# A change to a kernel

A Trainium2 kernel in raw Bass. Each change is traced through the code before it is run; then its result is given, and at the end why.

## The inputs

From the reference program:

~~~python
D_MODEL = 1024
BATCH = 1
SEQ = 512
DEPTH = 2
GRID_W = 64
CTX_LEN = 256
HEAD_DIM = 64
MIX_HEADS = D_MODEL // HEAD_DIM
A_Q_HEADS = MIX_HEADS // 2
A_KV_HEADS = A_Q_HEADS // 4
B_Q_HEADS = MIX_HEADS - A_Q_HEADS
B_KV_HEADS = B_Q_HEADS // 4
WINDOW = 128
BLOCK = 128
NA_ROWS = 8
NA_COLS = 16
NA_QCOLS = 16
NA_KCOLS = NA_QCOLS + NA_COLS
C_HEADS = D_MODEL // (2 * HEAD_DIM)
C_V_DIM = 2 * HEAD_DIM
D_FF = 4 * D_MODEL
ROPE_THETA = 10000.0
EPS = 1e-6
A_QW = A_Q_HEADS * HEAD_DIM
A_KVW = A_KV_HEADS * HEAD_DIM
B_QW = B_Q_HEADS * HEAD_DIM
B_KVW = B_KV_HEADS * HEAD_DIM
EVEN_WIDTHS = (A_QW, A_KVW, A_KVW, B_QW, B_KVW, B_KVW)
EVEN_IN = A_QW + 2 * A_KVW + B_QW + 2 * B_KVW
EVEN_OUT = A_QW + B_QW
C_QKW = C_HEADS * 2 * HEAD_DIM
C_VW = C_HEADS * C_V_DIM
ODD_IN = 2 * C_QKW + C_VW
CONV_CH = D_MODEL // 4
CONV_WIDTH = 31
ATT_WIDTH = 3 * D_MODEL // 8
N_ATT_HEADS = ATT_WIDTH // HEAD_DIM
DILATION_PAIRS = ((128, 1), (512, 4), (2048, 16))
ATT_BLOCK = 128
N_MOD = 6
def setup_inputs(seed=0):
    out = dict(first_inputs(seed))
    for name, value in second_inputs(seed + 1).items():
        if name != "x":
            out[name + "_2"] = value
    return out
def setup_inputs(seed=0):
    import zlib
    import numpy as np
    out = dict(_drawn_inputs(seed))
    spreads = {}
    factors = {'norm1_g': 5.637,
     'a_sink': 8.0,
     'b_rpb': 8.0,
     'lam_q1': 8.0,
     'lam_k1': 3.196,
     'lam_q2': 3.333,
     'subln_g': 6.189,
     'norm1_w_2': 3.652,
     'conv_a_b_2': 8.0,
     'ln_a_w_2': 21.166,
     'ln_a_b_2': 52.612,
     'lb_gamma_2': 5.688,
     'rec_norm_w_2': 6.145,
     'norm2_w_2': 6.507}
    for name, (base, spread) in spreads.items():
        noise = np.random.default_rng([zlib.crc32(name.encode()), seed]).standard_normal(out[name].shape)
        drawn = base * np.exp(spread * noise) if base else spread * noise
        out[name] = jnp.asarray(drawn.astype(out[name].dtype))
    for name, factor in factors.items():
        out[name] = (out[name] * factor).astype(out[name].dtype)
    return out
~~~

## The kernel

This version passes the check below. Parts that the changes do not touch are left out, as marked.

~~~python
import math
from contextlib import ExitStack
import numpy as np
import concourse.bass as bass
from concourse import mybir
F32 = mybir.dt.float32
I32 = mybir.dt.int32
ALU = mybir.AluOpType
ACT = mybir.ActivationFunctionType
AX_X = mybir.AxisListType.X
P = 128
D = 1024
KT = D // P
S = 512
C = 256
T = S + C
# ... lines 17 to 30 left out
RING = 4
ARENA_F = 27200 + 300
ARING = 4
# ... lines 34 to 38 left out
    def __init__(self, form, weight, chunks, by, role, index, source="h", cols=None, extra=None, squared=False):
        self.form, self.weight, self.by, self.role, self.index = form, weight, by, role, index
# ... lines 41 to 55 left out
def plan():
    phases = []
    def add(kind, layer, groups=(), **more):
# ... lines 59 to 61 left out
    add("ada", 0)
    for layer in range(2):
        add("norm", layer, stats(), which=1, cols=T)
        if layer == 0:
            g = [Group("feat", "even_in", full(nb), "act", "rope_q", nb, cols=T) for nb in range(4)]
            g += [Group("feat", "even_in", full(4), "act", "rope_k", 0, cols=T)]
            g += [Group("tok", "even_in", full(5), "act", "va", 0)]
            g += [Group("feat", "even_in", full(6 + nb), "dve", "plain_q", 4 + nb, cols=T) for nb in range(4)]
# ... lines 70 to 72 left out
        else:
            g = [Group("feat", "odd_in", full(nb), "act", "rope_q", nb, cols=S) for nb in range(8)]
            g += [Group("feat", "odd_in", full(8 + nb), "act", "rope_k", nb, cols=T) for nb in range(8)]
            g += [Group("tok", "odd_in", full(16 + nb), "dve", "v1", nb) for nb in range(8)]
        add("linear", layer, g)
        add("attention", layer)
        cols = T if layer == 0 else S
        add("linear", layer, [Group("feat", f"out{layer}", full(nb), "dve", "residual", nb, source="y", cols=cols, extra=G1, squared=True)
                              for nb in range(KT)])
        add("norm", layer, stats(), which=2, cols=cols)
        g = []
        for half in range(2):
            g += [Group("feat", f"mlp1_{layer}", full(half * HALF + j), "act", "relu", j, cols=cols) for j in range(HALF)]
            g += [Group("feat", f"mlp2_{layer}", [(nb, half * HALF, KT), (nb, half * HALF + KT, KT)],
                        "dve", "residual", nb, source="hid", cols=cols, extra=G2, squared=half == 1) for nb in range(KT)]
        add("linear", layer, g)
    for layer in (2, 3):
# ... lines 90 to 101 left out
        add("linear", layer, g)
# ... lines 103 to 105 left out
        add("linear", layer, [Group("feat", f"out{layer}", full(nb), "dve", "residual", nb, source="y", cols=S, extra=G1, squared=True)
                              for nb in range(KT)])
# ... lines 108 to 112 left out
        g += [Group("feat", f"down{layer}", [(nb, 0, 8), (nb, 8, 8), (nb, 16, 6)],
                    "dve", "residual", nb, source="hid", cols=S, extra=G2, squared=True) for nb in range(KT)]
        add("linear", layer, g)
# ... lines 116 to 121 left out
            g.n = n
            n += 1
    return phases, chunks
# ... lines 125 to 135 stand in the diff
def attention_items(layer):
    if layer == 0:
        return ([("a", h, n) for n in range(4) for h in range(8)] + [("b", h, m) for m in range(4) for h in range(8)]
# ... lines 139 to 142 left out
def constants():
# ... lines 144 to 155 left out
    for v, m in enumerate((0, 1, 3)):
# ... lines 157 to 166 left out
    for li, m in enumerate(LEVELS):
# ... lines 168 to 172 left out
    return dict(cos=cos, sin=sin, win=win, na=na.reshape(P, 3, 256), dist=rel * np.ones((P, 1)), logc=logc * np.ones((P, 1)),
                lev=lev, ident=np.eye(P))
SLOPES = [2.0 ** (-8.0 * i / 6) for i in range(1, 7)]
def build(nc, a, out):
    PHASES, CHUNKS = plan()
    with ExitStack() as ctx:
        def sb(name, shape, dt=F32):
            return ctx.enter_context(nc.sbuf_tensor(name, shape, dt))
        def sem(name):
            return ctx.enter_context(nc.semaphore(name))
        ps = ctx.enter_context(nc.psum_tensor("ps", [P, 8, 512], F32))
        psf = ps[:, :, :].rearrange("p b n -> p (b n)")
        ring = sb("ring", [P, RING, KT, P])
        X = sb("resid", [P, KT, T])
# ... lines 187 to 193 stand in the diff
        SQG = ARENA[:, 17000 + 3 * T + S:17000 + 3 * T + 3 * S].rearrange("p (s t) -> p s t", s=2)
        ones = sb("ones", [P, P])
        ones4 = sb("ones4", [P, P])
        ident = sb("ident", [P, P])
# ... lines 198 to 202 left out
        gvec = sb("gvec", [P, 4, 2, KT])
        fin_g = sb("fin_g", [P, 2, KT])
        csil = sb("csil", [P, 2, D])
        aring = sb("aring", [P, ARING, D])
        small = sb("small", [P, 64])
        off = [0]
        def carve(n, pattern=None, **k):
            v = ARENA[:, off[0]:off[0] + n]
            off[0] += n
            assert off[0] <= ARENA_F, off[0]
            return v.rearrange(pattern, **k) if pattern else v
        off[0] = 0
# ... lines 215 to 217 left out
        mark = off[0]
# ... lines 219 to 222 left out
        VBT = PB.rearrange("p s t -> p (s t)")[:, 2 * T:2 * T + 1280]
        base_small = off[0]
        off[0] = 8 * T + 2 * T
        BM = carve(8 * 3 * 256, "p (h v k) -> p h v k", h=8, v=3)
        off[0] = base_small
# ... lines 228 to 235 left out
        QB1 = carve(8 * 2 * P, "p (b t) -> p b t", b=8)
        after_att = off[0]
# ... lines 238 to 246 stand in the diff
        off[0] = max(HALF * T, NB2 * S)
        UG = carve(2 * S, "p (s t) -> p s t", s=2)
# ... lines 249 to 251 left out
        off[0] = 0
# ... lines 253 to 260 left out
        at_conv = off[0]
        SGA = carve(2 * S, "p (b t) -> p b t", b=2)
        AP_ = carve(2 * (S + 2 * PAD), "p (b t) -> p b t", b=2)
        AC = carve(2 * S, "p (b t) -> p b t", b=2)
        AQ = carve(2 * S, "p (b t) -> p b t", b=2)
        at_att2 = off[0]
        off[0] = at_conv
# ... lines 268 to 271 left out
        end1 = off[0]
        off[0] = at_att2
        LTMP = carve(6 * S, "p (b t) -> p b t", b=6)
        off[0] = at_conv - 6 * S
        WL = carve(14 * S, "p (v t) -> p v t", v=14)
# ... lines 277 to 282 left out
        SO = JUNK[:, 0:S].rearrange("p (t v) -> p t v", t=4)
        end2 = off[0]
        AM = ARENA[:, 0:8 * S].rearrange("p (h j t) -> p h j t", h=2, j=4)
        SQR = ARENA[:, 8 * S:8 * S + 512].rearrange("p (h v) -> p h v", h=2)
        SO_BANK = (4, 6)
        def level_queries(v):
            k = v % 8
            return (X, H)[k // 4][:, 2 * (k % 4):2 * (k % 4) + 2, S:T]
        def own_values(hx):
            return ps[:, SO_BANK[hx], :].rearrange("p (t v) -> p t v", t=4)[:, :, 64 * hx:64 * hx + 64]
        def diagonal(hx):
            return ARENA[:, 4 * S * hx:4 * S * hx + 5 * S].rearrange("p (t r) -> p t r", r=S + P)[:, :, 0:P]
        off[0] = max(end1, end2, at_att2)
# ... lines 296 to 301 left out
        GTMP = carve(24, "p (k b) -> p k b", k=4)
        RNW = carve(3)
# ... lines 304 to 310 stand in the diff
        group_freed = [sem(f"group_freed{i}") for i in range(NSLOT)]
        phase_done = sem("phase_done")
        act_chain = sem("act_chain")
        dve_chain = sem("dve_chain")
        pool_chain = sem("pool_chain")
        setup_done = sem("setup_done")
        ada_arrived = [sem(f"ada_arrived{i}") for i in range(ARING)]
        ada_used = sem("ada_used")
        ada_first = sem("ada_first")
        cond2_in = sem("cond2_in")
        cond2_sig = sem("cond2_sig")
        resid_ready = sem("resid_ready")
        sq_ready = sem("sq_ready")
        sq_summed = sem("sq_summed")
# ... lines 325 to 330 left out
        scaled_ready = sem("scaled_ready")
        h_ready = sem("h_ready")
# ... lines 333 to 339 stand in the diff
        relu_ready = sem("relu_ready")
        scores_ready = sem("scores_ready")
# ... lines 342 to 378 left out
        layer_in = sem("layer_in")
# ... lines 380 to 402 left out
        met = {i: n + 1 for n, i in enumerate(
            [i for i, ph in enumerate(PHASES) if ph["kind"] in ("attention", "conv", "scan")
# ... lines 405 to 436 left out
        def product(pe, g):
# ... lines 438 to 440 left out
            src = sources(g)
            if g.form == "turn":
                pe.wait_ge(vbt_ready, 1)
                for t in range(8 * g.index, min(8 * g.index + 8, 10)):
                    mm = nc.tensor.transpose(slot[:, (t % 8) * P:(t % 8 + 1) * P], VBT[:, t * P:(t + 1) * P], ident[:, :])
                mm.then_inc(vb_turned, 1)
                return
            nkt = sum(n for _, _, n in g.chunks)
            if g.form == "feat":
                kt = 0
                for ci, (_, _, n) in enumerate(g.chunks):
                    c = g.first + ci
                    pe.wait_ge(w_arrived[c % RING], 16 * (c // RING + 1))
                    for k in range(n):
                        if g in after_norm:
                            pe.wait_ge(h_ready, KT * after_norm.index(g) + kt + 1)
                        if g.source == "hid" and g.index == 0:
                            if g.weight.startswith("mlp"):
                                pe.wait_ge(squared, relu_groups.index(hidden_of(g, kt)) + 1)
                            else:
                                pe.wait_ge(hid_ready, ffn_groups.index(hidden_of(g, kt)) // 2 + 1)
                        for lo, hi in ((0, S), (S, T)):
                            if lo >= g.cols:
                                continue
                            mm = nc.tensor.matmul(slot[:, lo:hi], ring[:, c % RING, k, :], src[:, kt, lo:hi],
                                                  start=kt == 0, stop=kt == nkt - 1)
                        kt += 1
                    mm.then_inc(chunk_done, 1)
# ... lines 469 to 473 left out
            for t, lhs in enumerate(tiles):
                for k in range(KT):
                    mm = nc.tensor.matmul(slot[:, t * P:(t + 1) * P], lhs[:, k], ring[:, c % RING, k, :],
                                          start=k == 0, stop=k == KT - 1)
            mm.then_inc(chunk_done, 1)
        def phase_index(kind, layer, nth=0):
            return [i for i, ph in enumerate(PHASES) if ph["kind"] == kind and ph["layer"] == layer][nth]
        first0 = phase_index("norm", 0)
# ... lines 482 to 488 left out
        def loads_until(i):
            return 16 * sum(n for j, n in n_loads.items() if j <= i)
        N_CONST = 16 * 3
        MOD = modulation_plan(PHASES)
        mod_items = [it for i in sorted(MOD) for it in MOD[i]]
        mod_base = {i: sum(len(MOD[j]) for j in MOD if j < i) for i in range(len(PHASES) + 1)}
# ... lines 495 to 512 left out
        scan_phases = [i for i, ph in enumerate(PHASES) if ph["kind"] == "scan"]
        def ranges(cols):
            return [(0, S, 0), (S, T, 1)][:1 if cols == S else 2]
        def pieces(layer, item):
# ... lines 517 to 548 left out
            q = Q2[:, blk, n * P:(n + 1) * P] if h % 2 == 0 else X[:, 2 * blk + n // 2, S + n % 2 * P:S + (n % 2 + 1) * P]
# ... lines 550 to 554 left out
        def y_target(layer, pair):
            its = value_items(layer)
            kind, h, n = (its[pair] if layer == 1 else its[2 * pair])[:3]
            if layer == 0:
                blk = h // 2 + (4 if kind in ("b", "cb") else 0)
                if kind == "a":
                    return H[:, blk, n * P:(n + 1) * P]
                if kind == "b":
                    return H[:, blk, 0:S].rearrange("p (r c) -> p r c", c=GRID)[:, :, 16 * n:16 * n + 16]
                return H[:, blk, S + n * P:S + (n + 1) * P]
            if layer == 1:
                return H[:, h, n * P:(n + 1) * P]
            return H[:, 2 + h // 2, n * P:(n + 1) * P]
# ... lines 568 to 573 left out
        PT_BANK = (4, 5)
        O_BANK, Y_BANK = 6, 7
        @block.sync
        def _(sp):
            def load(dst, src, s=consts_in):
# ... lines 579 to 597 stand in the diff
                    sp.wait_ge(chunk_done, c - RING + 1)
# ... lines 599 to 605 stand in the diff
            for kt in range(KT):
                sp.wait_ge(out_ready, kt + 1)
                sp.dma_start(out[kt], H[:, kt, 0:S]).then_inc(out_stored, 16)
            sp.wait_ge(out_stored, 16 * KT)
        @block.tensor
        def _(pe):
            def attention(layer):
# ... lines 613 to 617 left out
                def scores(i):
# ... lines 619 to 621 left out
                    for k, off_ in ks:
# ... lines 623 to 625 left out
                        mm = nc.tensor.matmul(s_slot(i)[:, off_:off_ + n], q, k, start=True, stop=True)
                    mm.then_inc(scores_ready, 1)
                def turn(j):
                    nt = key_tiles(vals[j])
# ... lines 630 to 637 left out
                    for t in range(nt):
                        src = pb[:, 2 * (j % 2) if layer == 1 else j % 2, t * P:(t + 1) * P]
                        mm = nc.tensor.transpose(ps[:, PT_BANK[t // 4], (t % 4) * P:(t % 4 + 1) * P], src, ident[:, :])
                    mm.then_inc(pt_ready, 1)
                def values(j):
                    nt = key_tiles(vals[j])
                    vt = pieces(layer, vals[j] if layer != 1 else vals[j])[2]
                    pe.wait_ge(pt_copied_act, vbase + j + 1)
                    if nt > 4:
# ... lines 647 to 649 left out
                    for t in range(nt):
                        mm = nc.tensor.matmul(ps[:, O_BANK, (j % 2) * P:(j % 2 + 1) * P], pt[:, j % 2, t * P:(t + 1) * P],
                                              vt[t], start=t == 0, stop=t == nt - 1)
                    mm.then_inc(o_ready, 1)
                def turn_y(y):
# ... lines 655 to 657 left out
                    nc.tensor.transpose(ps[:, Y_BANK, (y % 2) * P:(y % 2 + 1) * P], yt[:, y % 2, :], ident[:, :]).then_inc(yt_ready, 1)
# ... lines 659 to 670 left out
            def norm(i, g, cols):
                n = norm_phases.index(i)
                slot = psf[:, g.slot * 1024:(g.slot + 1) * 1024]
# ... lines 674 to 681 stand in the diff
                    pe.wait_ge(sqg_summed, KT - 2)
                    for t in range(nt):
                        nc.tensor.matmul(slot[:, 8 + t:9 + t], ACCG[:, t * P:(t + 1) * P], ones[:, 0:1], start=False, stop=False,
                                         skip_group_check=True)
                    pe.wait_ge(sqg_ready, KT)
                    for t in range(nt):
# ... lines 688 to 695 stand in the diff
                for t in range(nt):
                    mm = nc.tensor.matmul(slot[:, t * P:(t + 1) * P], roots[:, 1, t:t + 1].broadcast_to([P, P]), ident[:, :],
                                          start=True, stop=True)
                if i == double:
                    for t in range(nt):
                        mm = nc.tensor.matmul(slot[:, 512 + t * P:512 + (t + 1) * P], roots[:, 3, t:t + 1].broadcast_to([P, P]), ident[:, :],
                                              start=True, stop=True)
                mm.then_inc(rstd_spread, 1)
            def conv(i):
                n = conv_phases.index(i)
                pe.wait_ge(conv_ready, 2 * n + 2)
                for b in range(2):
                    mm = nc.tensor.matmul(ps[:, 0, :], ones4[:], AC[:, b, :], start=b == 0, stop=b == 1)
                mm.then_inc(ln_mean, 1)
                pe.wait_ge(ln_step, n + 1)
                for b in range(2):
                    mm = nc.tensor.matmul(ps[:, 1, :], ones4[:], AQ[:, b, :], start=b == 0, stop=b == 1)
                mm.then_inc(ln_mean, 1)
            def scan(i):
                n = scan_phases.index(i)
                for b in range(3):
                    blk = 3 * n + b
                    for d in range(2):
                        pe.wait_ge(unit_ready, 2 * blk + d + 1)
                        for hx in range(2):
                            rows = slice(64 * hx, 64 * hx + 64)
                            for j in range(d, 4):
# ... lines 723 to 725 left out
                                for t in (range(j, 4) if d == 0 else range(j)):
# ... lines 727 to 732 left out
                                    mm = nc.tensor.matmul(ps[:, r % 2, t * P:(t + 1) * P], lhs, rhs, start=True, stop=True)
                                mm.then_inc(pair_ready, 1)
                        for li in range(7):
# ... lines 736 to 739 left out
                            for t in range(4):
                                mm = nc.tensor.matmul(ps[:, 2 + v % 2, t * P:(t + 1) * P], WL[:, 7 * d + li, t * P:(t + 1) * P],
                                                      level_queries(v)[:, t // 2, t % 2 * P:(t % 2 + 1) * P], start=True, stop=True)
                            mm.then_inc(level_ready, 1)
# ... lines 744 to 749 left out
                        for hx in range(2):
# ... lines 751 to 753 left out
                            for t in range(4):
                                for j in range(4):
                                    mm = nc.tensor.matmul(ps[:, SO_BANK[hx], t * P:(t + 1) * P], AM[:, hx, j, t * P:(t + 1) * P],
                                                          VR[:, j, P * b:P * b + P], start=j == 0, stop=j == 3)
                            mm.then_inc(so_ready, 1)
                turn_rec(3 * n + 2)
            def turn_rec(blk):
# ... lines 761 to 763 left out
                for t in range(4):
                    mm = nc.tensor.transpose(ps[:, 5, t * P:(t + 1) * P], SO[:, t, :], ident[:, :])
                mm.then_inc(syt_ready, 1)
# ... lines 767 to 783 left out
        def _(act):
# ... lines 785 to 845 left out
            def attention(layer):
# ... lines 847 to 869 left out
                def take_o(j):
                    act.wait_ge(o_ready, vbase + j + 1)
                    pair = j if layer == 1 else j // 2
                    if layer == 1:
# ... lines 874 to 877 left out
                        nc.scalar.activation(SUBT, o, ACT.Square, scale=small[:, 28 + j % 4:29 + j % 4],
# ... lines 879 to 894 left out
                    if j >= 2:
                        take_o(j - 2)
# ... lines 897 to 903 stand in the diff
                    if j >= 3:
                        act.wait_ge(sqg_summed, j - 2)
                    nc.scalar.activation(dst, X[:, j, 0:S], ACT.Square, scale=fin_g[:, 0, j:j + 1]).then_inc(sqg_ready, 1)
            def norm(i, ph):
# ... lines 908 to 910 left out
                cols, nt = ph["cols"], ph["cols"] // P
                nc.scalar.activation(roots[:, 0, KT - 1:KT], small[:, 40:41], ACT.Sqrt)
                act.wait_ge(stats_ready, n + 1)
                nc.scalar.activation(roots[:, 0, 0:nt], slot[:, 0:nt], ACT.Sqrt, bias=small[:, 40:41]).then_inc(stats_root, 1)
                if i == double:
                    act.wait_ge(mean_ready, 1)
                    nc.scalar.activation(roots[:, 2, 0:nt], roots[:, 2, 0:nt], ACT.Sqrt, bias=small[:, 40:41]).then_inc(mean_root, 1)
# ... lines 918 to 920 left out
                for kt in range(KT):
                    for lo, hi, s in ranges(cols):
                        act.wait_ge(scaled_ready, KT * n + kt + 1)
                        x = nc.scalar.activation(H[:, kt, lo:hi], H[:, kt, lo:hi], ACT.Identity,
                                                 bias=mod[:, layer, (SH1 if ph["which"] == 1 else SH2) + kt, s:s + 1])
                    x.then_inc(h_ready, 1)
            def conv(i):
                n = conv_phases.index(i)
                for b in range(2):
                    act.wait_ge(ln_x, 3 * n + 1)
                    nc.scalar.activation(AQ[:, b, :], AC[:, b, :], ACT.Square)
# ... lines 932 to 934 left out
                for b in range(2):
                    act.wait_ge(ln_x, 3 * n + 2 + b)
                    nc.scalar.activation(H[:, b, 0:S], AC[:, b, :], ACT.Silu, scale=CAV[:, b, 1:2], bias=CAV[:, b, 2:3])
            def fetch_mod(k):
                layer, nb, _ = mod_items[k]
                if k >= ARING:
                    act.wait_ge(ada_used, k - ARING + 1)
                act.dma_start(aring[:, k % ARING, :], a[f"ada{layer}"][nb]).then_inc(ada_arrived[k % ARING], 16)
            def fetch_mods(share):
                for k in share:
                    if k + ARING < len(mod_items):
                        fetch_mod(k + ARING)
# ... lines 947 to 951 left out
            def scan(i):
# ... lines 953 to 963 left out
                for u in range(6):
# ... lines 965 to 977 left out
                    for hx in range(2):
# ... lines 979 to 981 left out
                            act.wait_ge(sor_ready, hh - 1)
                        nc.scalar.activation(SQR[:, hx, :].rearrange("p (t v) -> p t v", t=4), own_values(hx), ACT.Square, scale=0.125).then_inc(sosq_ready, 1)
# ... lines 984 to 992 stand in the diff
                if i == cond2_phase:
                    act.wait_ge(cond2_in, 16)
                    nc.scalar.activation(ARENA[:, 15500:15500 + D], csil[:, 0, :], ACT.Sigmoid).then_inc(cond2_sig, 1)
                if kind in ("norm", "final"):
                    norm(i, ph)
                    if i in first_loads:
                        act.wait_ge(layer_in, loads_until(i))
                    if i == first1:
                        act.wait_ge(lam_sums, 1)
                        nc.scalar.activation(LAMS[:, 2:4], LAMS[:, 0:2], ACT.Exp).then_inc(lam_exp, 1)
# ... lines 1003 to 1010 stand in the diff
                            take(g)
                        if g.squared:
                            n_sq = square_groups.index(g)
                            act.wait_ge(resid_ready, n_sq + 1)
                            square(n_sq // KT + 1, g.index, g.cols)
# ... lines 1016 to 1026 left out
        def _(dve):
# ... lines 1028 to 1095 left out
            def attention(layer):
# ... lines 1097 to 1100 left out
                def maxima(i):
# ... lines 1102 to 1114 left out
                    if item[0] == "b":
                        v = (0, 1, 1, 2)[item[2]]
                        chain(nc.vector.tensor_tensor(s[:, 0:256], s[:, 0:256], BM[:, item[1], v, :], ALU.add))
# ... lines 1118 to 1158 left out
                def take_y(y):
                    dve.wait_ge(yt_ready, ybase + y + 1)
                    src = ps[:, Y_BANK, (y % 2) * P:(y % 2 + 1) * P]
                    dst = y_target(layer, y)
                    if layer == 1:
                        nc.vector.tensor_scalar(dst, src, SUBG, 1.0 - LAM_INIT, ALU.mult, ALU.mult).then_inc(yt_taken, 1)
                    else:
                        if len(dst.shape) == 3:
                            src = src.rearrange("p (r c) -> p r c", c=16)
                        nc.vector.tensor_copy(dst, src).then_inc(yt_taken, 1)
# ... lines 1169 to 1181 left out
                        copy_pt(j - 1)
                    if j >= 3 and j - 3 in ys:
                        take_y(ys[j - 3])
            def modulate(share):
                for k in share:
# ... lines 1187 to 1193 stand in the diff
                            x.then_inc(ada_first, 1)
                            firsts[0] += 1
                            dve.wait_ge(ada_first, firsts[0])
                        else:
                            nc.vector.tensor_tensor_reduce(wt, wt, csil[:, 0, :], 1.0, adab[:, layer, nb:nb + 1],
                                                           ALU.mult, ALU.add, mod[:, layer, nb, 0:1]).then_inc(ada_used, 1)
            firsts = [0]
            def norm(i, ph):
# ... lines 1202 to 1205 left out
                cols, nt = ph["cols"], ph["cols"] // P
                layer, which = ph["layer"], ph["which"] - 1
                def inverse():
                    dve.wait_ge(stats_root, n + 1)
                    if i != double:
                        nc.vector.reciprocal(roots[:, 1, 0:nt], roots[:, 0, 0:nt]).then_inc(stats_inv, 1)
                        return
                    chain(nc.vector.reciprocal(roots[:, 3, 0:nt], roots[:, 0, 0:nt]))
                    chain(nc.vector.tensor_tensor(roots[:, 2, 0:nt], slot[:, 8:8 + nt], roots[:, 3, 0:nt], ALU.mult))
                    nc.vector.tensor_tensor(roots[:, 2, 0:nt], roots[:, 2, 0:nt], roots[:, 3, 0:nt], ALU.mult).then_inc(mean_ready, 1)
                    dve.wait_ge(mean_root, 1)
                    chain(nc.vector.reciprocal(roots[:, 1, 0:nt], roots[:, 2, 0:nt]))
                    nc.vector.tensor_tensor(roots[:, 1, 0:nt], roots[:, 1, 0:nt], roots[:, 3, 0:nt], ALU.mult).then_inc(stats_inv, 1)
                if i == first0:
# ... lines 1220 to 1222 left out
                if not final:
                    o = (SC1, SC2)[which]
                    dve.wait_ge(ada_used, mod_base[i])
                    for s_ in range(2 if cols == T else 1):
                        chain(nc.vector.scalar_tensor_tensor(out=gs[:, layer, which, :, s_], in0=mod[:, layer, o:o + KT, s_], scalar=1.0,
                                                             in1=gvec[:, layer, which, :], op0=ALU.add, op1=ALU.mult))
                    if i == double:
                        chain(nc.vector.tensor_tensor(gs[:, layer, which, :, 0], gs[:, layer, which, :, 0], fin_g[:, 0, :], ALU.mult))
                if i != first0:
                    inverse()
                dve.wait_ge(rstd_spread, n + 1)
                for kt in range(KT):
                    for lo, hi, s_ in ranges(cols):
                        scale = fin_g[:, 1, kt:kt + 1] if final else gs[:, layer, which, kt, s_:s_ + 1]
                        x = nc.vector.scalar_tensor_tensor(out=H[:, kt, lo:hi], in0=X[:, kt, lo:hi], scalar=scale,
                                                           in1=slot[:, lo:hi], op0=ALU.mult, op1=ALU.mult)
                    x.then_inc(out_ready if final else scaled_ready, 1)
                if i == double:
                    for kt in range(KT):
# ... lines 1242 to 1247 stand in the diff
                    chain(nc.vector.reduce_sum(LAMS[:, m:m + 1], LAMV[:, 2 * m, :], AX_X))
                dve.drain().then_inc(lam_sums, 1)
# ... lines 1250 to 1310 left out
            def scan(i):
# ... lines 1312 to 1319 left out
                def exponents(u):
# ... lines 1321 to 1324 left out
                    src = e[:, :, 1 - d:129 - d]
                    for li, m in enumerate(LEVELS):
                        nb = 64 // m
# ... lines 1328 to 1357 left out
                def merge(blk, d):
                    dve.wait_ge(pair_taken, pair_index(blk, d, 1, 3) + 1)
                    for li, m in enumerate(LEVELS):
# ... lines 1361 to 1364 left out
                        nb = 64 // m
                        mask = LEVM.bitcast(I32)[:, d, li, :].rearrange("p (b m) -> p b m", m=m).unsqueeze(1).broadcast_to([P, 4, nb, m])
                        for hx in range(2):
                            dst = diagonal(hx).rearrange("p t (b x m) -> p t x b m", x=2, m=m)[:, :, 1 - d]
                            src = ps[:, 2 + v % 2, :].rearrange("p (t h b m) -> p h t b m", t=4, h=2, m=m)[:, hx]
# ... lines 1370 to 1387 left out
                def finish(blk):
                    dve.wait_ge(syt_ready, blk + 1)
                    b = blk % 3
                    nc.vector.scalar_tensor_tensor(out=H[:, 5 + b, 0:S], in0=ps[:, 5, :], scalar=RNW[:, b:b + 1], in1=GR[:, b, :],
# ... lines 1392 to 1411 left out
            nc.vector.memset(ones[:], 1.0 / D)
# ... lines 1413 to 1416 left out
            chain(nc.vector.tensor_tensor(csil[:], csil[:], X_SG, ALU.mult))
            dve.drain().then_inc(setup_done, 1)
            dve.wait_ge(consts_in, N_CONST)
            for i, ph in enumerate(PHASES):
                kind, layer = ph["kind"], ph["layer"]
                if i in att23:
                    dve.wait_ge(layer_in, loads_until(i))
                if i in att23:
                    bias2()
                if i == cond2_phase:
                    dve.wait_ge(cond2_sig, 1)
                    chain(nc.vector.tensor_tensor(csil[:, 0, :], csil[:, 0, :], ARENA[:, 15500:15500 + D], ALU.mult))
                if kind in ("norm", "final"):
                    norm(i, ph)
                    if i in first_loads:
                        dve.wait_ge(layer_in, loads_until(i))
                    if i == first1:
                        lam1()
                    if i in first23:
# ... lines 1436 to 1440 left out
                        nc.vector.memset(X[0:64, 0:6, S:T], 0.0)
                elif kind == "linear":
                    for n, g in enumerate(ph["groups"]):
# ... lines 1444 to 1446 left out
                        if i in mixer_phases and n >= 4:
                            if n == 4:
                                dve.drain().then_inc(dve_chain, 1)
                                chain.n += 1
                                dve.wait_ge(dve_chain, chain.n)
# ... lines 1452 to 1457 stand in the diff
                    conv(i)
                elif kind == "scan":
# ... lines 1460 to 1462 left out
        def _(pool):
            def load(dst, src, s):
                nc.gpsimd.dma_start(dst, src).then_inc(s, 16)
            steps = [0]
            def inverse_root(dst, src):
                steps[0] += 1
# ... lines 1469 to 1487 stand in the diff
                    if j > 1:
                        pool.wait_ge(sqg_summed, j - 1)
                    nc.gpsimd.tensor_tensor(ACCG, ACCG, SQG[:, j % 2, :], ALU.add).then_inc(sqg_summed, 1)
            def layer_loads(i):
                if i == first0:
                    load(COS, a["cos"], layer_in)
                    load(SIN, a["sin"], layer_in)
                    load(WIN, a["win"], layer_in)
                    load(SINK, a["sink"], layer_in)
                    load(NA, a["na"], layer_in)
                    for r in range(ROWS):
                        src = bass.AP(a["rpb"].tensor, 31 * r, [[1, 16], [15 * 31, 8], [1, 265]])
                        load(RPBW[16 * r:16 * r + 16], src, layer_in)
                if i == first1:
                    load(COS, a["cos"], layer_in)
                    load(SIN, a["sin"], layer_in)
                    load(SUBG, a["subg"], layer_in)
                    load(LAMV, a["lam"], layer_in)
                if i in first23:
                    k = first23.index(i)
                    load(LEVM.bitcast(I32), a["lev"], layer_in)
                    load(CAW, a["caw"][k], layer_in)
                    load(CAV, a["cav"][k], layer_in)
                    load(GAM, a["gam"], layer_in)
                    load(RNW, a["rnw"][k], layer_in)
                if i in up23:
                    load(CFW, a["cfw"][up23.index(i)], layer_in)
                if i in att23:
                    load(BIAS[:, 0, :], a["dist"], layer_in)
                    load(BIAS[:, 1, :], a["logc"], layer_in)
# ... lines 1518 to 1520 left out
            for i, ph in enumerate(PHASES):
                kind, layer = ph["kind"], ph["layer"]
                if i == cond2_phase:
                    pool.wait_ge(ada_used, mod_base[i])
# ... lines 1525 to 1534 stand in the diff
                            n = rope_groups.index(g)
                            pool.wait_ge(rot_ready, n + 1)
# ... lines 1537 to 1543 left out
                        elif g.squared and 0 < g.index < KT - 1:
                            n = square_groups.index(g)
                            add_square(n // KT + 1, g.index, g.cols)
# ... lines 1547 to 1563 left out
                elif kind == "scan":
                    n = scan_phases.index(i)
                    def queries(u):
                        b, d = u // 2, u % 2
                        pool.wait_ge(decay_ready, 6 * n + u + 1)
                        for li, m in enumerate(LEVELS):
# ... lines 1570 to 1590 left out
                    for half in (X, H):
# ... lines 1592 to 1628 left out
    for layer in range(2):
# ... lines 1630 to 1659 left out
~~~

## The check

Each version is built for the chip and then run in the instruction-level simulator with its race detector on. The run must end, and the outputs must be finite and agree with the reference within bounds. A version can fail by a data race, a semaphore race, a deadlock, NaN or inf, wrong values, a read of memory that it has not written, or a refusal by the build. The simulator fills memory that was never written with NaN and refuses most reads of bytes that still belong to an earlier tile. The race detector takes semaphore waits and drains, with what follows from them, as order. Queue order serves between TensorE's matmuls and transposes, except in the row-tile case below; on another engine it does not order a compute instruction's write after an earlier compute instruction's read, whatever the distance. It also counts as data races, when nothing orders them, two engines on one PSUM bank and 32-partition quadrant, reads included; two matmuls from different row tiles of one tiling mode into one bank and quadrant; and two Pool instructions in which different Q7 cores both read or both write the same 16 partitions, the cores being counted from each operand's start partition. A wait on an engine's compute instruction covers its earlier compute instructions. Most reads of SBUF or PSUM bytes last written under another tensor's name are refused, padding included.

## Change 1, to the kernel above

~~~diff
--- before.py
+++ after.py
@@ -125,11 +125,12 @@
 def modulation_plan(phases):
     linear = [[i for i, ph in enumerate(phases) if ph["kind"] == "linear" and ph["layer"] == layer] for layer in range(4)]
     mlp = {layer: linear[layer][2:] for layer in range(4)}
-    found = {0: [(0, nb, 2) for nb in range(2 * KT)], linear[0][0]: [(0, nb, 2) for nb in range(2 * KT, 6 * KT)]}
+    found = {0: [(0, nb, 2) for nb in range(2 * KT)], linear[0][0]: [(0, nb, 2) for nb in range(2 * KT, 4 * KT)],
+             linear[0][1]: [(0, nb, 2) for nb in range(4 * KT, 5 * KT)]}
     def spread(items, over):
         for n, i in enumerate(over):
             found[i] = items[n * len(items) // len(over):(n + 1) * len(items) // len(over)]
-    spread([(1, nb, 2 if nb < 2 * KT else 1) for nb in range(6 * KT)], mlp[0])
+    spread([(0, nb, 2) for nb in range(5 * KT, 6 * KT)] + [(1, nb, 2 if nb < 2 * KT else 1) for nb in range(6 * KT)], mlp[0])
     spread([(2, nb, 1) for nb in range(6 * KT)], mlp[1])
     spread([(3, nb, 1) for nb in range(6 * KT)], mlp[2])
     return found
@@ -187,7 +188,10 @@
         H = sb("hbuf", [P, KT, T])
         ARENA = sb("arena", [P, ARENA_F])
         JUNK = sb("junk", [P, D])
-        X_SG = ARENA[:, 20900:20900 + 2 * D].rearrange("p (s d) -> p s d", s=2)
+        X_SG = ARENA[:, 17000:17000 + 2 * D].rearrange("p (s d) -> p s d", s=2)
+        FIRST_MODS = 16
+        def mod_rows(k):
+            return ARENA[:, k * D:(k + 1) * D] if k < FIRST_MODS else aring[:, k % ARING, :]
         ACC = ARENA[:, 17000:17000 + T]
         SQ = ARENA[:, 17000 + T:17000 + 3 * T].rearrange("p (s t) -> p s t", s=2)
         ACCG = ARENA[:, 17000 + 3 * T:17000 + 3 * T + S]
@@ -238,9 +242,8 @@
         KP1 = ARENA[:, 15872:15872 + 2 * T].rearrange("p (b t) -> p b t", b=2)
         V0 = ARENA[:, 8 * T + 2 * T + 6144:8 * T + 2 * T + 6144 + 16 * P].rearrange("p (t v) -> p t v", t=16)
         assert 8 * T + 2 * T + 6144 + 16 * P <= mark
-        off[0] = 0
-        NA = carve(3 * 256, "p (v k) -> p v k", v=3)
-        RPBW = carve(8 * 265, "p (h k) -> p h k", h=8)
+        NA = ARENA[:, 21504:21504 + 3 * 256].rearrange("p (v k) -> p v k", v=3)
+        RPBW = ARENA[:, 24990:24990 + 8 * 265].rearrange("p (h k) -> p h k", h=8)
         off[0] = 0
         HID = carve(NB2 * S, "p (b t) -> p b t", b=NB2)
         HID1 = ARENA[:, 0:HALF * T].rearrange("p (b t) -> p b t", b=HALF)
@@ -304,7 +307,7 @@
         ONE1 = carve(P)
         consts_in = sem("consts_in")
         cond_in = sem("cond_in")
-        x_in = sem("x_in")
+        x_in = [sem(f"x_in{kt}") for kt in range(KT)]
         late_in = sem("late_in")
         w_arrived = [sem(f"w_arrived{i}") for i in range(RING)]
         chunk_done = sem("chunk_done")
@@ -333,7 +336,6 @@
         mean_ready = sem("mean_ready")
         mean_root = sem("mean_root")
         ln_root = sem("ln_root")
-        bias_ready = sem("bias_ready")
         rope_in = sem("rope_in")
         rot_ready = sem("rot_ready")
         rot_scaled = sem("rot_scaled")
@@ -579,19 +581,23 @@
                 sp.dma_start(dst, src).then_inc(s, 16)
             def first_mod(k):
                 layer, nb, _ = mod_items[k]
-                if k >= ARING:
+                if k >= FIRST_MODS:
                     sp.wait_ge(ada_used, k - ARING + 1)
-                sp.dma_start(aring[:, k % ARING, :], a[f"ada{layer}"][nb]).then_inc(ada_arrived[k % ARING], 16)
+                sp.dma_start(mod_rows(k), a[f"ada{layer}"][nb]).then_inc(ada_arrived[k % ARING], 16)
             load(csil[:, 0, :], a["cond"][:, 0, :], cond_in)
             load(csil[:, 1, :], a["cond"][:, 1, :], cond_in)
             load(adab[:], a["ada_b"], cond_in)
-            for k in range(ARING):
+            load(gvec[:], a["norm_g"])
+            load(ident[:], a["ident"])
+            load(fin_g[:], a["fin_g"])
+            for k in range(4):
                 first_mod(k)
             for kt in range(KT):
-                load(X[:, kt, :], a["xT"][kt], x_in)
-            load(ident[:], a["ident"])
-            load(gvec[:], a["norm_g"])
-            load(fin_g[:], a["fin_g"])
+                load(X[:, kt, :], a["xT"][kt], x_in[kt])
+                if kt % 2:
+                    first_mod(4 + kt // 2)
+            for k in range(8, FIRST_MODS):
+                first_mod(k)
             def chunk(c):
                 name, nb, k0, nk = CHUNKS[c]
                 if c >= RING:
@@ -599,7 +605,7 @@
                 sp.dma_start(ring[:, c % RING, 0:nk, :], a[name][nb, :, k0:k0 + nk, :]).then_inc(w_arrived[c % RING], 16)
             for c in range(RING):
                 chunk(c)
-            for k in range(ARING, mod_base[1] + ARING):
+            for k in range(FIRST_MODS, FIRST_MODS + ARING):
                 first_mod(k)
             for c in range(RING, len(CHUNKS)):
                 chunk(c)
@@ -674,8 +680,15 @@
                 nt = cols // P
                 if g.n >= NSLOT:
                     pe.wait_ge(group_freed[g.slot], g.freed_before)
-                pe.wait_ge(sq_summed, (KT - 2) * (n + 1))
-                for t in range(nt):
+                if i == first0:
+                    for j in range(KT - 1):
+                        pe.wait_ge(sq_ready, j + 1)
+                        for t in range(nt):
+                            nc.tensor.matmul(slot[:, t:t + 1], H[:, j, t * P:(t + 1) * P], ones[:, 0:1], start=j == 0 and t == 0,
+                                             stop=False, skip_group_check=True)
+                else:
+                    pe.wait_ge(sq_summed, (KT - 2) * n)
+                for t in range(nt if i != first0 else 0):
                     nc.tensor.matmul(slot[:, t:t + 1], ACC[:, t * P:(t + 1) * P], ones[:, 0:1], start=t == 0, stop=False,
                                      skip_group_check=True)
                 if i == double:
@@ -688,8 +701,9 @@
                         nc.tensor.matmul(slot[:, 8 + t:9 + t], SQG[:, 1, t * P:(t + 1) * P], ones[:, 0:1], start=False, stop=True,
                                          skip_group_check=True)
                 pe.wait_ge(sq_ready, KT * (n + 1))
+                last = H[:, KT - 1, :] if i == first0 else SQ[:, 1, :]
                 for t in range(nt):
-                    mm = nc.tensor.matmul(slot[:, t:t + 1], SQ[:, 1, t * P:(t + 1) * P], ones[:, 0:1], start=False, stop=True,
+                    mm = nc.tensor.matmul(slot[:, t:t + 1], last[:, t * P:(t + 1) * P], ones[:, 0:1], start=False, stop=True,
                                           skip_group_check=True)
                 mm.then_inc(stats_ready, 1)
                 pe.wait_ge(stats_inv, n + 1)
@@ -897,7 +911,7 @@
             def square(n, j, cols):
                 dst = ACC if j == 0 else SQ[:, j % 2, :]
                 if j >= 3:
-                    act.wait_ge(sq_summed, (KT - 2) * n + j - 2)
+                    act.wait_ge(sq_summed, (KT - 2) * (n - 1) + j - 2)
                 nc.scalar.activation(dst[:, 0:cols], X[:, j, 0:cols], ACT.Square).then_inc(sq_ready, 1)
                 if norm_phases[n] == double:
                     dst = ACCG if j == 0 else SQG[:, j % 2, :]
@@ -984,9 +998,9 @@
             act.wait_ge(cond_in, 48)
             nc.scalar.activation(X_SG, csil[:], ACT.Sigmoid).then_inc(sig_ready, 1)
             act.wait_ge(setup_done, 1)
-            act.wait_ge(x_in, 16 * KT)
             for j in range(KT):
-                square(0, j, T)
+                act.wait_ge(x_in[j], 16)
+                nc.scalar.activation(H[:, j, 0:T], X[:, j, 0:T], ACT.Square).then_inc(sq_ready, 1)
             act.wait_ge(consts_in, N_CONST)
             for i, ph in enumerate(PHASES):
                 kind, layer = ph["kind"], ph["layer"]
@@ -1003,8 +1017,6 @@
                     if i in first23:
                         act.wait_ge(gam_ready, first23.index(i) + 1)
                         nc.scalar.activation(GTMP[:, 1:3], GTMP[:, 1:3], ACT.Exp).then_inc(gam_exp, 1)
-                    if i == first0:
-                        act.wait_ge(bias_ready, 1)
                 elif kind == "linear":
                     for n, g in enumerate(ph["groups"]):
                         if g.by in ("act", "act+dve"):
@@ -1187,7 +1199,7 @@
                     layer, nb, w = mod_items[k]
                     dve.wait_ge(ada_arrived[k % ARING], 16 * (k // ARING + 1))
                     for c in reversed(range(w)):
-                        wt = aring[:, k % ARING, :]
+                        wt = mod_rows(k)
                         if c == 1:
                             x = nc.vector.tensor_tensor_reduce(JUNK[:], wt, csil[:, 1, :], 1.0, adab[:, layer, nb:nb + 1],
                                                                ALU.mult, ALU.add, mod[:, layer, nb, 1:2])
@@ -1242,6 +1254,13 @@
                         nc.vector.scalar_tensor_tensor(out=X[:, kt, 0:S], in0=X[:, kt, 0:S], scalar=fin_g[:, 0, kt:kt + 1],
                                                        in1=slot[:, 512:512 + S], op0=ALU.mult, op1=ALU.mult)
                 dve.drain().then_inc(group_freed[g.slot], 1)
+            def bias0():
+                for v, shift in enumerate((0, -8, -16)):
+                    for h in range(8):
+                        src = RPBW[:, h, 248 - shift:249 - shift]
+                        src = bass.AP(src.tensor, src.offset, [src.ap[0], [-31, 8], [-1, 32]])
+                        nc.vector.tensor_tensor(BM[:, h, v, :].rearrange("p (r c) -> p r c", r=8), src,
+                                                NA[:, v, :].rearrange("p (r c) -> p r c", r=8), ALU.add)
             def lam1():
                 for m in range(2):
                     chain(nc.vector.tensor_tensor(LAMV[:, 2 * m, :], LAMV[:, 2 * m, :], LAMV[:, 2 * m + 1, :], ALU.mult))
@@ -1452,6 +1471,8 @@
                             taps(range((n - 4) * 2, min((n - 3) * 2, CONV)))
                             if g.role == "z":
                                 clamps(mixer_phases.index(i), g.index)
+                    if i == first0 + 1:
+                        bias0()
                 elif kind == "attention":
                     attention(layer)
                 elif kind == "conv":
@@ -1469,19 +1490,10 @@
                 nc.gpsimd.tensor_scalar(src, src, EPS, None, ALU.add).then_inc(pool_step, 1)
                 pool.wait_ge(pool_step, steps[0])
                 return nc.gpsimd.tensor_tensor(dst, src, small[:, 44:44 + dst.shape[1]], ALU.pow)
-            def bias0():
-                pool.wait_ge(layer_in, loads_until(first0))
-                for v, shift in enumerate((0, -8, -16)):
-                    for h in range(8):
-                        src = RPBW[:, h, 248 - shift:249 - shift]
-                        src = bass.AP(src.tensor, src.offset, [src.ap[0], [-31, 8], [-1, 32]])
-                        x = nc.gpsimd.tensor_tensor(BM[:, h, v, :].rearrange("p (r c) -> p r c", r=8), src,
-                                                    NA[:, v, :].rearrange("p (r c) -> p r c", r=8), ALU.add)
-                x.then_inc(bias_ready, 1)
             def add_square(n, j, cols):
                 pool.wait_ge(sq_ready, KT * n + j + 1)
                 if j > 1:
-                    pool.wait_ge(sq_summed, (KT - 2) * n + j - 1)
+                    pool.wait_ge(sq_summed, (KT - 2) * (n - 1) + j - 1)
                 nc.gpsimd.tensor_tensor(ACC[:, 0:cols], ACC[:, 0:cols], SQ[:, j % 2, 0:cols], ALU.add).then_inc(sq_summed, 1)
                 if norm_phases[n] == double:
                     pool.wait_ge(sqg_ready, j + 1)
@@ -1525,10 +1537,6 @@
                     load(csil[:, 0, :], a["cond"][:, 2, :], cond2_in)
                 if i in first_loads:
                     layer_loads(i)
-                if i == first0:
-                    bias0()
-                    for j in range(1, KT - 1):
-                        add_square(0, j, T)
                 if kind == "linear":
                     for g in ph["groups"]:
                         if g.role.startswith("rope"):
~~~

### Trace

1. Hunks in order.
- `modulation_plan`: layer 0's items are split over phases 0, `linear[0][0]`, `linear[0][1]` and `mlp[0]`.
- `X_SG` moves to ARENA 17000–19048. `mod_rows(k)` gives ARENA row k for k < 16, otherwise `aring`.
- `NA` moves to 21504–22272 and `RPBW` to 24990–27110.
- `x_in` becomes eight semaphores; `bias_ready` goes.
- SP load order changes: `first_mod` waits only for k >= 16.
- PE `norm` sums squares from H for `first0`; the `sq_summed` counts shift by 6.
- ACT writes the first squares into H and loses the `bias_ready` wait.
- DVE reads `mod_rows(k)`; `bias0` moves from Pool to DVE, after phase `first0 + 1`.
- Pool loses `bias0` and norm 0's `add_square`.

2. Modulation plan. KT = 8, so phase 0 has items 0–15, `linear[0][0]` 16–31, `linear[0][1]` 32–39, and the mlp phase 40–47 followed by layer 1's 48. Is each item made before use? The out0 residual uses G1, and norm 2 waits `dve.wait_ge(ada_used, mod_base[i])`, which counts all 40. The residual with `extra=G2` comes after 16 relu groups in the mlp phase. Lines 1444–1446, which place `modulate` there, are left out. If G2 is taken early, the ring helps: item k's load waits `ada_used, k - ARING + 1`, so DVE's later `ada_arrived` wait also covers item k-4. No printed line shows a fault.

3. X_SG at 17000. ACT writes it, DVE multiplies csil by it, then drains into `setup_done`. ACC and SQ are first written at n = 1, far later and behind `resid_ready`. X_SG's 2048 floats end at 19048; row 15 ends at 16384. The regions are disjoint.

4. Squares in H. ACT does `act.wait_ge(x_in[j], 16)` with one DMA on each semaphore, so 16 means landed. PE waits `sq_ready, j + 1` for j = 0..6, then 8. Ones: PE reads `ones[:, 0:1]`, written by a DVE memset. ACT waits `setup_done`, raised by a drain, before its first square, so `sq_ready` carries that. Accumulation: `start=j == 0 and t == 0` clears the bank's bits once; columns 1–5 find clear bits and overwrite at j = 0, then add for j = 1..7. The Trainium skill's PSUM page describes exactly that idiom for disjoint columns. DVE overwrites H only after `rstd_spread`, which PE raises after its last H read. Sound.

5. `sq_summed` counts. Norm 0 adds none. For n = 1, PE waits 6; the Pool adds j = 1..6, six increments. ACT at j = 3 waits 1, at j = 7 waits 5; Pool at j = 2 waits 1, at j = 6 waits 5. For n = 2 the base is 6. `sq_ready` still gets eight for norm 0. The counts agree.

6. Constants. gvec, ident and fin_g go to the default `consts_in`: 48 = `N_CONST`. They are only waited for in full.

7. First modulation loads. Old code: for k >= 4 SP waited `ada_used, k - ARING + 1` before issuing, so item k-4 had been waited for and used before load k could add to `ada_arrived[k % ARING]`. New code: `if k >= FIRST_MODS:` drops that wait for k = 4..15. The increment is still `.then_inc(ada_arrived[k % ARING], 16)`. For semaphore 0, loads k = 0, 4, 8, 12 are all issued by SP with no wait between them; semaphore 3 has 3, 7, 11, 15.

8. DVE's side: `dve.wait_ge(ada_arrived[k % ARING], 16 * (k // ARING + 1))`. For k = 0 the wait is 16, k = 4 is 32, k = 8 is 48, k = 12 is 64. Can the 16 for k = 0 come from another load? Each DMA adds its 16 in parts from engines that finish independently. The skill's DMA page says completion is not FIFO per issuing engine, and that two DMAs in flight on one semaphore let the earlier one's wait pass early; it asks for one semaphore per in-flight slot. Load 4's engines can fill load 0's count. Do the intervening x loads separate them? They are merely queued between, on the same SP queue, with no wait.

9. Is there another order? SP's own program between k = 0 and k = 15 has only `load` and `first_mod` with no `wait_ge`. DVE's earlier waits are on other semaphores. Nothing ties load 4's start to load 0's completion. Only the 64 for k = 12 to 15 is a total. Thus the waits at 16, 32 and 48 can be met by different increments, and DVE's `wt` read is not ordered after its DMA write. This is a semaphore race, with a data race on ARENA rows as its consequence. The change gave `x_in` one semaphore per tile, but the mod rows kept four semaphores for sixteen loads.

10. Loads k = 16..19. SP waits `ada_used` 13..16, so item k-4 is used, and 64 was reached before the fifth increment. Their ring slots have no earlier tenant. From k = 20 the ACT fetch keeps the old guard.

11. ARENA reuse. Rows 7–13 cover BM (7680–13824). DVE finishes modulating items 0–15, norm's `dve.drain()` follows, and `bias0` writes after it. ACT's later phase-2 writes follow `h_ready`, hence `scaled_ready`, a later DVE instruction. The removed `bias_ready` guarded NA and RPBW at offset 0, which have moved.

12. `bias0` on DVE. `dve.wait_ge(layer_in, loads_until(i))` at `first0` covers NA and RPBW. Both inputs start at partition 0 in SBUF. BM's read in `maxima` comes at the `"b"` items, after the chained work of 32 `"a"` items. Whether phase 2 evacuations or COS, SIN and WIN touch 21504–22272 or 24990–27110 depends on carves left out, so that stays undecided.

13. Weighing. Steps 2–6 and 10–12 show no printed fault. Step 9 is met earliest, at the first `ada_arrived` wait, and follows from the structure. The forecast is a semaphore race on `ada_arrived`. The remaining doubt is whether the checker treats same-queue DMA completions as ordered; no skill statement grants that.

Verdict before the run: it fails with a semaphore race (chance of passing: 24 in 100).

### Result

The version failed with a semaphore race.

~~~text
SemaphoreRace: DVE (I-14452) waits for semaphore $125 ada_arrived0 >= 16, which can be met by SP (I-58) (incremented it to 16) and also by SP (I-78) (incremented it to 64): on hardware the wait may pass after either.
~~~

## Trying a fix

Steps 7 to 9 found it: DVE's wait for ada_arrived0 >= 16 is met by SP's I-58 (count 16) or I-78 (count 64). The sixteen early loads need sixteen semaphores, which keeps them in flight together; waiting for totals of 64 would delay item 0 behind item 12.

~~~diff
--- before.py
+++ after.py
@@ -318,5 +318,5 @@
         pool_chain = sem("pool_chain")
         setup_done = sem("setup_done")
-        ada_arrived = [sem(f"ada_arrived{i}") for i in range(ARING)]
+        ada_arrived = [sem(f"ada_arrived{i}") for i in range(FIRST_MODS)]
         ada_used = sem("ada_used")
         ada_first = sem("ada_first")
@@ -584,5 +584,5 @@
                 if k >= FIRST_MODS:
                     sp.wait_ge(ada_used, k - ARING + 1)
-                sp.dma_start(mod_rows(k), a[f"ada{layer}"][nb]).then_inc(ada_arrived[k % ARING], 16)
+                sp.dma_start(mod_rows(k), a[f"ada{layer}"][nb]).then_inc(ada_arrived[k if k < FIRST_MODS else k % ARING], 16)
             load(csil[:, 0, :], a["cond"][:, 0, :], cond_in)
             load(csil[:, 1, :], a["cond"][:, 1, :], cond_in)
@@ -1198,5 +1198,8 @@
                 for k in share:
                     layer, nb, w = mod_items[k]
-                    dve.wait_ge(ada_arrived[k % ARING], 16 * (k // ARING + 1))
+                    if k < FIRST_MODS:
+                        dve.wait_ge(ada_arrived[k], 16)
+                    else:
+                        dve.wait_ge(ada_arrived[k % ARING], 16 * (k // ARING - 2))
                     for c in reversed(range(w)):
                         wt = mod_rows(k)
~~~

Items 0 to 15 each wait for 16 on their own semaphore. Item 16 reuses ada_arrived[0] at 32 and item 20 at 48, each load issued behind ada_used, so after the earlier wait. ACT's fetches start at item 20 and keep their index. Twelve more semaphores must fit, which left-out declarations could upset. The larger risk is a hidden overlap in ARENA, because the places of COS, SIN and WIN are not printed. Chance of passing: 77 in 100.

The patched version passed the check.

The pass confirms that one semaphore for each of the first sixteen loads, with the counts restarted at 32 from item 16, ends the semaphore race; it was not run on a chip. The patch cures the fault. It adds no wait, keeps all sixteen loads in flight and gives up only twelve more semaphores, which fitted. The ARENA overlap that the forecast feared, a guess at left-out carves, did not stop the run.

## Why change 1 failed

The message gives the rule: a wait that increments of two unordered loads can meet may pass after either. The Trainium skill's DMA page agrees: completions through one queue are not ordered, and each in-flight slot needs its own semaphore.

Before the change, SP waited from `k >= ARING` on until item k-4 was used, so the later increment was ordered after the earlier wait.

A chip could be harmed too: the DMA page reports stale data, in one test program on trn2, when two in-flight DMAs shared a semaphore.

The trace in hindsight. The forecast was right. Steps 7 to 9 decided it. The result settles step 13's doubt for this wait: the checker does not take the increments that these two DMAs of one queue make to one semaphore as ordered. Step 8 used load 4 as its example; the message names a later increment of the same semaphore, by the same mechanism. The data race on the ARENA rows named in step 9 was not the fault reported, and the patched version, where each row has its own semaphore, shows none. Where steps 11 and 13 place the modulation rests on left-out lines, as do steps 2 and 12 in part; the pass of the patched version raised no objection to those places.

To carry over. When a change removes a wait between DMAs so that more are in flight, count how many now share each semaphore. A wait below the total can be met by a later load, unless that load's increment is ordered after the wait or after the increments that the wait counts. Where no such order holds, give each load in flight its own semaphore, or wait for the total of the loads that share one.
